# A change to a kernel

A Trainium2 kernel in Tile. Each change is traced through the code before it is run; then its result is given, and at the end why.

## The inputs

From the reference program:

~~~python
D_MODEL = 1024
BATCH = 1
SEQ = 256
DEPTH = 2
CTX_LEN = 256
GRID_W = 64
M_WIDTH = D_MODEL // 2
M_HEAD_DIM = 128
M_HEADS = M_WIDTH // M_HEAD_DIM
N_WIDTH = D_MODEL - M_WIDTH
N_HEAD_DIM = 64
N_HEADS = N_WIDTH // N_HEAD_DIM
MIX_WIDTH = M_WIDTH + N_WIDTH
G_COLS = 4 * M_HEADS
Q_COLS = 2 * M_WIDTH + N_WIDTH
KV_COLS = 2 * M_WIDTH + G_COLS + 2 * N_WIDTH
N_IN = Q_COLS + KV_COLS
CONV_WIDTH = 3
CHUNK = 128
WIN_H = 8
WIN_W = 16
ROPE_AXIS_DIM = M_HEAD_DIM // 2
ROPE_BASE = 10000.0
N_EXPERTS = 16
N_GROUPS = 4
EXPERTS_PER_GROUP = N_EXPERTS // N_GROUPS
TOP_K = 2
MOE_D_FF = 512
NORM_EPS = 1e-6
F_BIAS_LO = 3.0
F_BIAS_HI = 6.0
kernel_name = "hybrid_mlstm_natten_grouped_moe_dit"
_drawn_inputs = setup_inputs
def setup_inputs(seed: int = 0) -> dict:
    key = jax.random.key(seed)
    ks = jax.random.split(key, 24)
    f32 = jnp.float32
    def nrm(k, shape, s):
        return jax.random.normal(k, shape, f32) * s
    gate_base = jnp.concatenate([jnp.zeros((M_HEADS,), f32), jnp.linspace(F_BIAS_LO, F_BIAS_HI, M_HEADS),
                                 jnp.zeros((M_HEADS,), f32), jnp.linspace(F_BIAS_LO, F_BIAS_HI, M_HEADS)])
    return {
        "x": nrm(ks[0], (BATCH, SEQ, D_MODEL), 1.0),
        "c": nrm(ks[1], (BATCH, D_MODEL), 1.0),
        "ctx": nrm(ks[2], (BATCH, CTX_LEN, D_MODEL), 1.0),
        "c_ctx": nrm(ks[3], (D_MODEL,), 1.0),
        "ada_w": nrm(ks[4], (DEPTH, D_MODEL, 6 * D_MODEL), 0.5 * D_MODEL ** -0.5),
        "ada_b": nrm(ks[5], (DEPTH, 6 * D_MODEL), 0.02),
        "norm1_w": 1.0 + nrm(ks[6], (DEPTH, D_MODEL), 0.02),
        "w_in": nrm(ks[7], (DEPTH, D_MODEL, N_IN), D_MODEL ** -0.5),
        "conv_w": nrm(ks[8], (DEPTH, CONV_WIDTH, 2 * M_WIDTH), CONV_WIDTH ** -0.5),
        "conv_b": nrm(ks[9], (DEPTH, 2 * M_WIDTH), 0.02),
        "gate_b": gate_base[None, :] + nrm(ks[10], (DEPTH, G_COLS), 0.1),
        "mnorm_w": 1.0 + nrm(ks[11], (DEPTH, M_WIDTH), 0.02),
        "rpb": nrm(ks[12], (DEPTH, N_HEADS, 2 * WIN_H - 1, 2 * WIN_W - 1), 0.1),
        "w_out": nrm(ks[13], (DEPTH, MIX_WIDTH, D_MODEL), MIX_WIDTH ** -0.5),
        "norm2_w": 1.0 + nrm(ks[14], (DEPTH, D_MODEL), 0.02),
        "router_w": nrm(ks[15], (D_MODEL, N_EXPERTS), D_MODEL ** -0.5),
        "router_b": nrm(ks[16], (N_EXPERTS,), 0.01),
        "exp_w1": nrm(ks[17], (DEPTH, N_EXPERTS, D_MODEL, MOE_D_FF), D_MODEL ** -0.5),
        "exp_w3": nrm(ks[18], (DEPTH, N_EXPERTS, D_MODEL, MOE_D_FF), D_MODEL ** -0.5),
        "exp_w2": nrm(ks[19], (DEPTH, N_EXPERTS, MOE_D_FF, D_MODEL), MOE_D_FF ** -0.5),
        "final_norm_w": 1.0 + nrm(ks[20], (D_MODEL,), 0.02),
    }
def setup_inputs(seed=0):
    import zlib
    import numpy as np
    out = dict(_drawn_inputs(seed))
    spreads = {}
    factors = {'norm1_w': 8.0, 'conv_b': 44.52, 'mnorm_w': 5.593, 'rpb': 8.0, 'final_norm_w': 8.817}
    for name, (base, spread) in spreads.items():
        noise = np.random.default_rng([zlib.crc32(name.encode()), seed]).standard_normal(out[name].shape)
        drawn = base * np.exp(spread * noise) if base else spread * noise
        out[name] = jnp.asarray(drawn.astype(out[name].dtype))
    for name, factor in factors.items():
        out[name] = (out[name] * factor).astype(out[name].dtype)
    return out
~~~

## The kernel

This version passes the check below. Parts that the changes do not touch are left out, as marked.

~~~python
# ... lines 1 to 5 stand in the diff
from concourse import mybir
from concourse.bass import ds
F32 = mybir.dt.float32
F32R = mybir.dt.float32r
BF = mybir.dt.bfloat16
I32 = mybir.dt.int32
AF = mybir.ActivationFunctionType
# ... lines 13 to 16 left out
P = 128
D = 1024
KT = D // P
SEQ = 256
T = 512
DEPTH = 2
NIN = 3600
HM = 4
NE = 16
# ... lines 26 to 29 left out
T2, T4 = 8, 3
# ... lines 31 to 34 left out
def bcast(ap, shape):
    return ap.to_broadcast(shape)
def weave(main, fill, per):
    due = 0.0
    for i, _ in enumerate(main):
        due += per(i) if callable(per) else per
        while due >= 1:
            due -= 1
            if next(fill, None) is None:
                due = -1e9
    for _ in fill:
        pass
def chain(*gens):
    for g in gens:
        for _ in g:
            yield True
def alternate(a, b):
    gens = [a, b]
    while gens:
        g = gens.pop(0)
        if next(g, None):
            gens.append(g)
            yield True
def run(gen):
    for _ in gen:
        pass
class Stream:
# ... lines 62 to 64 left out
    def preload(self, n):
        while n and self.units:
            self.raws.append(self.K.load(self.units.pop(0)))
            n -= 1
    def next(self, ahead=None):
        ahead = self.ahead if ahead is None else ahead
        while len(self.parts) < 1 + ahead and (self.raws or self.units):
            if not self.raws:
                self.preload(1)
            self.parts.append(self.K.split(self.raws[0], 2 * self.q))
            self.q ^= 1
            if not self.q:
                self.raws.pop(0)
        return self.parts.pop(0)
class Kernel:
# ... lines 80 to 84 left out
    def constants(self):
# ... lines 86 to 91 left out
        jp = self.work.tile([P, 512], I32, name="jp", tag="t2", bufs=T2)[:, :P]
        nc.gpsimd.iota(jp, pattern=[[1, P]], base=0, channel_multiplier=-1)
        self.ident = p.tile([P, P], F32, name="ident")
        nc.vector.tensor_scalar(self.ident, jp, 0.0, None, op0=ALU.is_equal)
        self.identb = p.tile([P, P], BF, name="identb")
        nc.vector.tensor_scalar(self.identb, jp, 0.0, None, op0=ALU.is_equal)
# ... lines 98 to 116 left out
        slots = self.work.tile([P, 512], F32, name="slots_f", tag="t2", bufs=T2)[:, :P]
        nc.gpsimd.iota(slots, pattern=[[1, P]], base=0, channel_multiplier=0,
                       allow_small_or_imprecise_dtypes=True)
        self.slots = p.tile([P, P], F32, name="slots")
        nc.vector.tensor_copy(self.slots, slots)
# ... lines 122 to 133 left out
        nc.gpsimd.dma_start(self.rb, bass.AP(tensor=a["router_b"].tensor, offset=a["router_b"].offset,
                                             ap=[[0, P], [1, NE]]))
    def row_bcast(self, name, off, n):
        t = self.a[name].tensor
        return bass.AP(tensor=t, offset=self.a[name].offset + off, ap=[[0, P], [1, n]])
    def load_x(self, g):
        self.nc.sync.dma_start(self.X[:, g], self.a["x" if g > 1 else "ctx"][g % 2 * P:(g % 2 + 1) * P])
    def load(self, src):
        pool = self.raws[self.nraw % len(self.raws)]
        self.nraw += 1
        t = pool.tile([P, 4, 512], F32, name="raw")
        self.nc.sync.dma_start(t, src.rearrange("(k p) n -> p k n", p=P))
        return t
    def split(self, raw, k, n=2):
        pool = self.hilos[self.nhilo % len(self.hilos)]
        self.nhilo += 1
        hi = pool.tile([P, 2, 512], F32R, name="whi")
        lo = pool.tile([P, 2, 512], F32R, name="wlo")
        self.nc.scalar.copy(hi[:, :n], raw[:, k:k + n])
        self.nc.vector.tensor_tensor(lo[:, :n], raw[:, k:k + n], hi[:, :n].bitcast(F32), op=ALU.subtract)
        return hi, lo
    def ps(self, dt=F32):
        return self.psum.tile([P, 512], dt, name="ps")
    def ada_raws(self, l, c):
        w = self.a["ada_w"]
        return [self.load(w[l, h * 512:(h + 1) * 512, c * 512:(c + 1) * 512]) for h in range(2)]
    def ada_bias(self, l, c, n, step):
        src = self.a["ada_b"]
        b = self.work.tile([P, 512], F32, name="abias", bufs=1)
        self.nc.gpsimd.memset(b, 0.0)
        self.nc.sync.dma_start(b[0:2 * n], bass.AP(tensor=src.tensor, offset=src.offset + l * 6 * D + c * 512,
                                                     ap=[[step * 512, n], [0, 2], [1, 512]]))
        return b
    def ada_chunk(self, acc, raws, i, first, last):
        for k in range(KT):
            q = k % 4
            self.nc.tensor.matmul(acc[q * 32:(q + 1) * 32], self.svec[:, k, 30 - 2 * i:62 - 2 * i],
                                  raws[k // 4][:, k % 4, :], start=first and k < 4, stop=last and k >= 4,
                                  tile_position=(0, 32 * q), skip_group_check=True)
    def ada_norm1(self, l, out, raws):
# ... lines 174 to 179 left out
        for half in range(2):
            b = self.ada_bias(l, half, 2, 2)
            acc = self.ps()
            for i in range(2):
                c = 2 * i + half
                self.ada_chunk(acc, raws[c] if c in raws else self.ada_raws(l, c), i, i == 0, i == 1)
                if i == 0:
                    yield True
            part = self.work.tile([P, 512], F32, name="part", tag="t2", bufs=T2)
            nc.vector.tensor_tensor(part, acc, b, op=ALU.add)
            ps = acc
            for j in range(4):
                nc.tensor.matmul(ps[:, 4 * j:4 * j + 4], part[:, j * P:(j + 1) * P], self.selrow[:, 0:4],
# ... lines 193 to 196 left out
            nc.vector.scalar_tensor_tensor(A[:, k:k + 4], p3[:, :, 1], 1.0, bcast(n1[:, k:k + 4, None], [P, 4, 2]),
                                           op0=ALU.add, op1=ALU.mult)
            yield True
    def ada_rows(self, l):
# ... lines 201 to 207 left out
        part = self.work.tile([P, 512], F32, name="part", tag="t2", bufs=T2)
        nc.vector.tensor_tensor(part, acc, b, op=ALU.add)
        ps = acc
        nc.tensor.matmul(ps[:32], self.selrow, part, start=True, stop=True)
        nc.scalar.copy(self.mods[:32], ps[:32])
        nc.vector.tensor_tensor(self.mods[32:64], ps[:32], self.mods[:32].bitcast(F32), op=ALU.subtract)
    def mod_bcast(self, mods, m, half, r):
        j = 2 * (m - 2) + half
        ps = self.ps()
        i = 2 * j + r
        self.nc.tensor.matmul(ps, bcast(self.modselr[:, i:i + 1], [64, P]), mods, start=True, stop=True)
        return ps
    def rstd(self, src, n, width, name):
        nc = self.nc
        ss = self.work.tile([P, 16], F32, name="ss" + name)
        junk = self.work.tile([P, 1024], F32, name="junk", tag="t4", bufs=T4)
        for i in range(n):
            nc.scalar.activation(junk[:, :width], src(i), AF.Square, accum_out=ss[:, i:i + 1])
# ... lines 226 to 229 left out
    def rstd_row(self, g):
        nc = self.nc
        ss = self.work.tile([P, 4], F32, name="n2q", bufs=4)
        junk = self.work.tile([P, 1024], F32, name="junk", tag="t4", bufs=T4)
        for half in range(2):
            s = slice(half * 512, (half + 1) * 512)
            nc.scalar.activation(junk[:, s], self.X[:, g, s], AF.Square, accum_out=ss[:, half:half + 1])
        nc.vector.tensor_scalar(ss[:, 2:3], ss[:, 0:1], 1.0 / D, EPS, op0=ALU.mult, op1=ALU.add)
        nc.vector.scalar_tensor_tensor(ss[:, 2:3], ss[:, 1:2], 1.0 / D, ss[:, 2:3], op0=ALU.mult, op1=ALU.add)
# ... lines 239 to 305 left out
        w = v8(self.raw.tile([P, 4, 512], F32, name="raw"))
        nc.sync.dma_start(w, self.a["w_gates"][l])
        yield True
        hi = v8(self.hilo.tile([P, 2, 512], F32R, name="whi"))
# ... lines 310 to 312 left out
        ps = self.ps()
# ... lines 314 to 320 left out
    def conv(self, l, accs, dst, ctx, k_side):
        nc, w = self.nc, self.work
        g0 = 0 if ctx else 1
        Y = []
        for i, ps in enumerate(accs):
            j = 4 * k_side + i
            src = ps.rearrange("p (g t) -> p g t", g=2)[:, g0:2]
# ... lines 328 to 352 left out
    def gates(self, l, got):
        nc, w, m = self.nc, self.work, self.mix
        ps = got[0]
        gb = w.tile([64, 2], F32, name="gb")
        nc.gpsimd.dma_start(gb, self.a["gate_cols"][l])
        I = w.tile([P, 512], F32, name="gI", tag="t2", bufs=T2)[:64]
# ... lines 359 to 367 left out
        R = 36
        I, Fr = I[:R], Fr[:R]
# ... lines 370 to 433 left out
    def mlstm_head(self, h, lat_only):
# ... lines 435 to 437 left out
        tiles = (2, 3) if lat_only else (0, 1, 2, 3)
# ... lines 439 to 441 left out
        for d in range(2):
# ... lines 443 to 453 left out
            wt = w.tile([P, 4, 1], F32, name="wtok", bufs=4)
# ... lines 455 to 522 left out
    def attention(self, l, tiles, done):
# ... lines 524 to 526 left out
        def scores(g, h):
# ... lines 528 to 531 left out
            if lat and h % 4 == 0:
                self.B = w.tile([P, 64, 4, 4], F32, name="rpbt", tag="t4", bufs=T4)
                src = self.a["rpb_rows"]
# ... lines 535 to 562 left out
        def values(g, h, t):
# ... lines 564 to 571 left out
            if h == 7:
                rs = w.tile([P, 8], F32, name="rs")
                nc.vector.reciprocal(rs, asum)
                no = w.tile([P, 512], F32, name="natt", tag="t2", bufs=T2)
                nc.vector.tensor_tensor(no.rearrange("p (h e) -> p h e", h=8), pO.rearrange("p (h e) -> p h e", h=8),
                                        bcast(rs[:, :, None], [P, 8, 64]), op=ALU.mult)
                later.append((g, no))
        ps, ts, later = {}, {}, []
        for u in range(len(units) + 3):
            if u < len(units):
                ps[u] = scores(*units[u])
            if later:
                done(*later.pop())
# ... lines 585 to 589 left out
        done(*later.pop())
    def transposed(self, src, dst_hi, dst_lo, s, full=None):
        nc = self.nc
        n = src.shape[1] // P
        for kg in range(0, n, 4):
            m = min(4, n - kg)
            pt = self.ps()
            for j in range(m):
                nc.tensor.transpose(pt[:, j * P:(j + 1) * P], src[:, (kg + j) * P:(kg + j + 1) * P], self.ident)
            p3 = pt[:, :m * P].rearrange("p (k t) -> p k t", k=m)
            nc.scalar.copy(dst_hi[:, kg:kg + m, s], p3)
            nc.vector.tensor_tensor(dst_lo[:, kg:kg + m, s], p3, dst_hi[:, kg:kg + m, s].bitcast(F32),
                                    op=ALU.subtract)
    def mixer(self, l):
        nc, tc, a = self.nc, self.tc, self.a
        last = l == DEPTH - 1
        tiles = (2, 3) if last else (0, 1, 2, 3)
        tok = slice(256, 512) if last else slice(0, 512)
        mp = lambda n, side=None: tc.tile_pool(name=f"{n}{l}", bufs=1, side=side, reuse_waits="tile")
        with mp("mixA") as m:
# ... lines 610 to 617 left out
            if l == 0:
                got = []
                st = self.win_stream(l, (C_Q, C_MK, C_MV, C_NQ, C_NK, C_NV, C_MO))
                self.front = got, self.proj_gates(l, got), st
            got, pg, st = self.front
            with tc.tile_pool(name=f"rawF{l}", bufs=2, reuse_waits="tile") as rawF, \
                    tc.tile_pool(name=f"hiloF{l}", bufs=1, reuse_waits="tile") as hiloF:
                self.raws = [self.raw, rawF, self.raw, rawF, self.raw]
                self.hilos = [self.hilo, hiloF, self.hilo]
                with tc.issue_after(self.yread.ins) if l else nullcontext():
                    self.mixer_front(l, got, pg, st, tok)
            self.raws, self.hilos = [self.raw], [self.hilo]
            with mp("mixN") as mn:
                self.mixn = mn
                self.winmask = mn.tile([P, 4, 64], F32, name="winmask")
                nc.gpsimd.dma_start(self.winmask, a["k_win"])
                mnw = mn.tile([P, 512], F32, name="mnw")
# ... lines 635 to 640 left out
                def ev_nq(acc):
                    for i, ps in enumerate(acc):
                        nc.scalar.activation(self.nqT[:, i, tok], ps[:, tok], AF.Copy, scale=0.125)
                def ev_nk(acc):
                    for i, ps in enumerate(acc):
                        nc.vector.tensor_copy(self.nkT[:, i], ps)
# ... lines 647 to 652 stand in the diff
                self.rawB = self.open_right("rawB", l, RAWB)
                self.raws = [self.raw, self.rawB] * 3 + [self.rawB]
                self.nraw = 0
                mt = []
                def head_norm(g):
                    hs = self.hsum[:, g].rearrange("p (h e) -> p h e", h=4)
                    r = self.rstd(lambda i: hs[:, i], 4, 128, "mh")
                    nc.vector.tensor_tensor(hs, hs, bcast(r[:, 0:4, None], [P, 4, P]), op=ALU.mult)
                def ev_mo(g, ps):
                    t = self.work.tile([P, 512], F32, name="mot", tag="t2", bufs=T2)
# ... lines 663 to 665 left out
                def mo():
                    proj = self.proj_tok(st, tiles, ev_mo)
                    next(proj)
# ... lines 669 to 671 left out
                    for _ in proj:
                        yield True
                    mt.extend((m.tile([P, KT, 512], F32R, name="hh"), m.tile([P, KT, 512], F32R, name="hl")))
                    for g in tiles:
                        self.transposed(self.hsum[:, g], mt[0][:, 0:4], mt[1][:, 0:4], slice(g * P, (g + 1) * P))
                        yield True
                def natt_done(g, no):
                    self.dump(f"mix{l}_{g}", no)
                    s = slice(g * P, (g + 1) * P)
                    self.transposed(no, mt[0][:, 4:8], mt[1][:, 4:8], s)
                fill = alternate(self.ada_rows(l), mo())
                self.fill, self.ada_next = iter(()), {}
                if not last:
                    self.fill = self.ada_norm1(l + 1, self.ada_out, self.ada_next)
                    fill = chain(fill, itertools.islice(self.fill, 2))
                weave(self.attention(l, tiles, natt_done), fill,
                      lambda i: 1 if i < 11 else 0.7 if last else 0.5)
            self.moeA = self.open_right("moeA", l, 1)
# ... lines 690 to 694 left out
    def mixer_front(self, l, got, pg, st, tok):
# ... lines 696 to 715 left out
        if l == 0:
# ... lines 717 to 724 left out
            R = {0: self.ada_raws(0, 0)}
# ... lines 726 to 758 left out
        rows = False
        for _ in q:
            rows = rows or next(gates) == "rows"
        for i, _ in enumerate(k):
            if i == 0:
                next(convs[0])
            for _ in range(l + 1):
                rows = rows or next(gates) == "rows"
        while not rows:
            rows = next(gates) == "rows"
        for i, _ in enumerate(v):
# ... lines 770 to 776 left out
    def next_front(self, l):
        got = []
        st = self.win_stream(l, (C_Q, C_MK, C_MV, C_NQ, C_NK, C_NV, C_MO))
        st.preload(1)
        self.front = got, self.proj_gates(l, got), st
    def out_proj(self, l, tiles, mh, ml, pool):
# ... lines 783 to 792 left out
        def add(half, g, acc):
            t = self.work.tile([P, 512], F32, name="ypr", tag="t2", bufs=T2)
            nc.vector.tensor_tensor(t, acc, mb[int(g < 2)], op=ALU.mult)
            x = self.X[:, g, half * 512:(half + 1) * 512]
            nc.vector.tensor_tensor(x, x, t, op=ALU.add)
        def square(half, g):
            junk = self.work.tile([P, 512], F32, name="junk2", tag="t2", bufs=T2)
            nc.scalar.activation(junk, self.X[:, g, half * 512:(half + 1) * 512], AF.Square,
                                 accum_out=self.ss2[:, half, g:g + 1])
        st.preload(4)
        kinds = sorted({int(g < 2) for g in tiles})
        mb = {}
        def mod2(half):
            for r in kinds:
                mb[r] = pool.tile([P, 512], F32, name=f"mb{r}")
                nc.scalar.copy(mb[r], self.mod_bcast(self.mods, 2, half, r))
        acc = None
        for k2 in range(4):
            part = st.next()
# ... lines 812 to 819 left out
        parts = [st.next() for _ in range(4)]
# ... lines 821 to 826 left out
        for n, g in enumerate(tiles):
# ... lines 828 to 842 left out
    def open_right(self, name, l, bufs):
        p = self.tc.tile_pool(name=f"{name}{l}", bufs=bufs, side="right", reuse_waits="tile")
        self.right.append(p)
        return p.__enter__()
# ... lines 847 to 852 stand in the diff
        kinds = (0,) if l else (1, 0)
        self.ss2 = m.tile([P, 2, 4], F32, name="ss2")
        self.r2 = m.tile([P, 4], F32, name="rstd2")
        self.logits = m.tile([P, 4, NE], F32, name="logits")
        self.A2 = {r: self.X[:, 0] if l else m.tile([P, D], F32, name=f"A2{r}") for r in kinds}
        self.S2 = {r: self.X[:, 1] if l else m.tile([P, D], F32, name=f"S2{r}") for r in kinds}
        if l:
            self.h2h = m.tile([P, nt, D], F32R, name="h2h")
# ... lines 861 to 867 stand in the diff
            nc.gpsimd.dma_start(self.A2[r], self.row_bcast("norm2_w", l * D, D))
        cols = self.ps()
        for b in range(4):
            nc.tensor.matmul(cols[:, b * 16:b * 16 + 16], self.mods[:, b * P:(b + 1) * P], self.modselr, start=True,
# ... lines 872 to 875 left out
        for half in range(2):
            k = slice(half * 4, half * 4 + 4)
            i = 2 * half
            nc.vector.tensor_copy(S[:, k], c3[:, :, 4 + i:6 + i])
            nc.vector.scalar_tensor_tensor(A[:, k], c3[:, :, 8 + i:10 + i], 1.0, bcast(n2[:, k, None], [P, 4, 2]),
                                           op0=ALU.add, op1=ALU.mult)
        self.rwA = {}
        for r in kinds:
            self.rwA[r] = m.tile([P, KT, 32], F32, name=f"rwA{r}")
            nc.vector.tensor_tensor(self.rwA[r], self.rw, bcast(A[:, :, r:r + 1], [P, KT, 32]), op=ALU.mult)
# ... lines 886 to 891 left out
        for r in range(2):
            nc.tensor.matmul(cols[:, 128 + r * NE:128 + (r + 1) * NE], bcast(part[:, r:r + 1], [P, P]),
# ... lines 894 to 896 left out
    def norm2_mods(self, r):
        nc = self.nc
        for half in range(2):
            s = slice(half * 512, (half + 1) * 512)
            nc.vector.scalar_tensor_tensor(self.A2[r][:, s], self.mod_bcast(self.mods, 4, half, r), 1.0,
                                           self.A2[r][:, s], op0=ALU.add, op1=ALU.mult)
            nc.scalar.copy(self.S2[r][:, s], self.mod_bcast(self.mods, 3, half, r))
    def norm2_logits(self, l, g, square=None):
# ... lines 905 to 907 left out
        for kg in range(2):
            pt = self.ps()
            for j in range(4):
                k = kg * 4 + j
                nc.tensor.transpose(pt[:, j * P:(j + 1) * P], self.X[:, g, k * P:(k + 1) * P], self.ident)
            hT.append(w.tile([P, 4, P], F32, name="h2T", tag="t2", bufs=T2))
            self.turned = (nc.scalar.copy if kg else nc.vector.tensor_copy)(hT[kg], pt.rearrange("p (k t) -> p k t", k=4))
# ... lines 915 to 917 left out
        nc.vector.tensor_scalar(q[:, 0:1], self.ss2[:, 0, g:g + 1], 1.0 / D, EPS, op0=ALU.mult, op1=ALU.add)
        nc.vector.scalar_tensor_tensor(q[:, 1:2], self.ss2[:, 1, g:g + 1], 1.0 / D, q[:, 0:1], op0=ALU.mult, op1=ALU.add)
# ... lines 920 to 925 left out
        part = w.tile([P, 512], F32, name="lpart", tag="t2", bufs=T2)[:, :P]
# ... lines 927 to 931 left out
    def norm2_rows(self, l, g):
        nc, w = self.nc, self.work
        r, i = int(g < 2), g - 2 if l else g
        h2 = w.tile([P, D], F32, name="h2", tag="t4", bufs=T4)
        for half in range(2):
            s = slice(half * 512, (half + 1) * 512)
            nc.vector.scalar_tensor_tensor(h2[:, s], self.X[:, g, s], self.r2[:, g:g + 1], self.A2[r][:, s], op0=ALU.mult,
                                           op1=ALU.mult)
            (nc.vector if half else nc.gpsimd).tensor_tensor(h2[:, s], h2[:, s], self.S2[r][:, s], op=ALU.add)
        if l:
            nc.scalar.copy(self.h2h[:, i], h2)
            nc.vector.tensor_tensor(self.h2l[:, i], h2, self.h2h[:, i].bitcast(F32), op=ALU.subtract)
        else:
            nc.sync.dma_start(self.hd[i * P:(i + 1) * P], h2)
    def weights(self, l):
        w13 = lambda e, h: [self.a[n][l, e, h * 512:(h + 1) * 512, :] for n in ("exp_w1", "exp_w3")] if e < NE else []
        yield from w13(0, 0)
        yield from w13(0, 1)
        for e in range(NE):
            yield from w13(e + 1, 0)
            for h in range(2):
                yield self.a["exp_w2"][l, e, :, h * 512:(h + 1) * 512]
            yield from w13(e + 1, 1)
    def prefetch(self, n):
        while len(self.loaded) < n:
            u = next(self.units, None)
            if u is None:
                break
            self.loaded.append(self.load(u))
    def take(self, n):
        self.prefetch(n)
        u, self.loaded = self.loaded[:n], self.loaded[n:]
        return u
    def moe(self, l):
        nc, tc, a = self.nc, self.tc, self.a
        tiles = (2, 3) if l else (0, 1, 2, 3)
        nt = len(tiles)
        with tc.tile_pool(name=f"moe{l}", bufs=1, reuse_waits="tile") as m, \
                tc.tile_pool(name=f"moe2{l}", bufs=2, reuse_waits="tile") as m2, \
                tc.tile_pool(name=f"raw{l}", bufs=RAW2, reuse_waits="tile") as raw2, \
                tc.tile_pool(name=f"hilo{l}", bufs=HILO2, reuse_waits="tile") as hilo2:
            self.m, self.m2 = m, m2
            self.raws = [self.rawB] * RAWB + [self.raw] * RAW + [raw2] * RAW2
            self.hilos = [self.hilo] * 2 + [hilo2] * HILO2
            self.nraw = self.nhilo = 0
            self.units, self.loaded = self.weights(l), []
            self.prefetch(len(self.raws))
            with tc.issue_after(self.scored.ins):
                next(self.fill, None)
            R = self.route(l, self.logits[:, :nt], nt)
            self.mb5, self.side = {}, []
            def mod5():
                for r in ((0,) if l else (1, 0)):
                    self.mb5[r] = self.X[:, 0] if l else self.moeA.tile([P, D], F32, name="S20" if r else "S21")
                    for half in range(2):
                        nc.scalar.copy(self.mb5[r][:, half * 512:(half + 1) * 512],
                                       self.mod_bcast(self.mods, 5, half, r))
            if l:
                self.experts_groups(l, nt, R, mod5)
                self.final()
                self.overflow_groups(l, nt, R)
# ... lines 993 to 1012 stand in the diff
    def route(self, l, lg, nt):
        nc, m, w = self.nc, self.m, self.work
        V = nc.vector
        sh = [P, nt, NE]
        t = lambda name, shape=sh: m.tile(shape, F32, name=name)
        col = lambda ap, n=NE: bcast(ap[:, :, None], [P, nt, n])
        mx, sm = t("r_mx", [P, nt]), t("r_sm", [P, nt])
        sc, sel = t("r_sc"), t("r_sel")
        V.tensor_reduce(mx, lg, axis=AX.X, op=ALU.max)
        V.tensor_tensor(sc, lg, col(mx), op=ALU.subtract)
        nc.scalar.activation(sc, sc, AF.Exp)
        V.tensor_reduce(sm, sc, axis=AX.X, op=ALU.add)
        V.reciprocal(sm, sm)
        V.tensor_tensor(sc, sc, col(sm), op=ALU.mult)
        V.tensor_tensor(sel, sc, bcast(self.rb[:, None, :], sh), op=ALU.add)
# ... lines 1028 to 1033 left out
        V.tensor_reduce(gs.rearrange("p t g -> p (t g)"), pr, axis=AX.X, op=ALU.max)
        V.tensor_reduce(mx, gs, axis=AX.X, op=ALU.max)
        V.tensor_tensor(key[:, :, :4], gs, col(mx, 4), op=ALU.is_equal)
        V.tensor_tensor(key[:, :, :4], key[:, :, :4], bcast(self.rank16[:, None, 0:4], [P, nt, 4]), op=ALU.mult)
        V.tensor_reduce(k1, key[:, :, :4], axis=AX.X, op=ALU.max)
        V.tensor_tensor(gs, key[:, :, :4], col(k1, 4), op=ALU.is_equal)
        sm4, low = t("r_sm4"), t("r_low", [P, nt, 4])
        o, b4 = sm4.rearrange("p t (g e) -> p (t g) e", g=4), [P, nt * 4, 4]
        V.tensor_scalar(low, gs, 1.0, -NEG, op0=ALU.subtract, op1=ALU.mult)
        V.tensor_tensor(o, s4, bcast(gs.rearrange("p t g -> p (t g)")[:, :, None], b4), op=ALU.mult)
        V.tensor_tensor(o, o, bcast(low.rearrange("p t g -> p (t g)")[:, :, None], b4), op=ALU.add)
        O = t("r_o", [P, 2, nt, NE])
        for c in range(2):
            V.tensor_reduce(mx, sm4, axis=AX.X, op=ALU.max)
            V.tensor_tensor(key, sm4, col(mx), op=ALU.is_equal)
            V.tensor_tensor(key, key, bcast(self.rank16[:, None, :], sh), op=ALU.mult)
            V.tensor_reduce(k1, key, axis=AX.X, op=ALU.max)
            V.tensor_tensor(O[:, c], key, col(k1), op=ALU.is_equal)
# ... lines 1052 to 1059 left out
        both, wt = t("r_both", [P, 2, nt * NE]), t("r_wt", [P, 2, nt])
# ... lines 1061 to 1075 left out
        slot = t("r_slot", [P, 2, nt])
# ... lines 1077 to 1088 left out
        return dict(slot=slot, val=val, cnt=cnt)
# ... lines 1090 to 1104 left out
    def route_groups(self, nt, gs, O, wt, key, pp):
# ... lines 1106 to 1111 left out
        V.tensor_reduce(cm, pp[:, 128:132], axis=AX.X, op=ALU.max)
# ... lines 1113 to 1115 left out
        for i in range(2):
            V.tensor_tensor(key, O[:, i], bcast(wt[:, i, :, None], [P, nt, NE]), op=ALU.mult)
# ... lines 1118 to 1122 left out
    def dispatch(self, nt, R, rnd, tag):
        nc, m = self.nc, self.m
        pd = self.ps()
        n = 0
        for c in range(2):
            slot = R["slot"][:, c]
            if rnd:
                less = m.tile([P, nt], F32, name="less")
                nc.vector.tensor_scalar(less, slot, float(rnd * P), None, op0=ALU.subtract)
                slot = less
            oh = self.work.tile([P, nt, P], F32R, name="oh", tag="t2", bufs=T2)
            nc.vector.tensor_tensor(oh, bcast(self.slots[:, None, :], [P, nt, P]), bcast(slot[:, :, None], [P, nt, P]),
                                    op=ALU.is_equal)
            for i in range(nt):
                mm = nc.tensor.matmul(pd[:, :4 * NE], oh[:, i], R["val"][:, i, c].rearrange("p f e -> p (f e)"),
                                      start=n == 0, stop=n == 2 * nt - 1)
                n += 1
        self.routed_mm = mm
        d = m.tile([P, 4, NE], F32, name="disp" + tag)
        nc.vector.tensor_copy(d, pd[:, :4 * NE].rearrange("p (f e) -> p f e", f=4))
        z = m.tile([P, 2, NE], F32, name="dispz" + tag)
        nc.vector.tensor_scalar(z, d[:, 0:2], 0.0, float(BIG), op0=ALU.is_equal, op1=ALU.mult)
        idx = m.tile([P, 2, NE], I32, name="idx" + tag)
# ... lines 1146 to 1152 stand in the diff
                                          bounds_check=ntok - 1, oob_is_err=False)
    def scatter(self, yd, idx, ntok, src):
        s = self.nc.gpsimd.indirect_dma_start(out=yd, out_offset=bass.IndirectOffsetOnAxis(ap=idx, axis=0),
                                              in_=src, in_offset=None, bounds_check=2 * ntok - 1, oob_is_err=False)
        return s
    def expert_in(self, x, acc):
# ... lines 1159 to 1161 left out
        for h in range(2):
            w13 = self.take(2)
            for q in range(2):
                for i, ps in enumerate(acc):
# ... lines 1166 to 1173 left out
    def expert_act(self, acc, gate):
        nc, m2 = self.nc, self.m2
        s = self.work.tile([P, FF], F32, name="s1", tag="t2", bufs=T2)
# ... lines 1177 to 1180 left out
        self.transposed(s, ah, al, slice(0, P))
        return ah, al
    def expert_out(self, aT, py, start, stop):
# ... lines 1184 to 1186 left out
        for half in range(2):
            for k2 in range(2):
                hi, lo = self.split(w2[half], k2 * 2)
                for kk in range(2):
                    k = k2 * 2 + kk
                    nc.tensor.matmul(py[half], ah[:, k], hi[:, kk], start=start and k == 0, stop=False)
                    nc.tensor.matmul(py[half], al[:, k], hi[:, kk], start=False, stop=False)
                    nc.tensor.matmul(py[half], ah[:, k], lo[:, kk], start=False, stop=stop and k == 3)
                self.aside()
    def aside(self):
        if self.side and next(self.side[0], None) is None:
            self.side.pop(0)
    def pipeline(self, x_of, gate_of, done, per):
        gens, accs = {}, {}
        def begin(e):
            accs[e] = []
            gens[e] = self.expert_in(x_of(e), accs[e])
            next(gens[e])
        begin(0)
        run(gens[0])
        for e in range(NE):
            if e + 1 < NE:
                begin(e + 1)
            aT = self.expert_act(accs[e], gate_of(e))
            if e % per == 0:
                py = [self.ps(), self.ps()]
            self.expert_out(aT, py, e % per == 0, e % per == per - 1)
            if e + 1 < NE:
                run(gens[e + 1])
            if e % per == per - 1:
                done(e, py)
# ... lines 1218 to 1224 stand in the diff
        scats = []
        gat = lambda e: self.gather(hd, idx[:, 0, e:e + 1], ntok, XG[e % 3]) if e < NE else None
        gat(0)
# ... lines 1228 to 1233 stand in the diff
            xl = m2.tile([P, KT, P], F32R, name="xl")
            self.transposed(XG[e % 3], xh, xl, slice(0, P))
            return xh, xl
# ... lines 1237 to 1242 stand in the diff
            sc = self.scatter(yd, idx[:, 1, e:e + 1], ntok, y)
# ... lines 1244 to 1251 stand in the diff
        def group(g):
            oh = m2.tile([P, nt, P], F32R, name="goh")
            for i in range(nt):
                self.routed = nc.vector.tensor_scalar(oh[:, i], self.slots, R["sg"][:, i, g:g + 1], None,
                                                      op0=ALU.is_equal)
# ... lines 1257 to 1259 left out
            for kg in range(2):
                for src, dst in ((self.h2h, xh), (self.h2l, xl)):
                    ps = self.ps()
                    for j in range(4):
                        k = kg * 4 + j
                        for i in range(nt):
                            nc.tensor.matmul(ps[:, j * P:(j + 1) * P], src[:, i, k * P:(k + 1) * P], oh[:, i],
                                             start=i == 0, stop=i == nt - 1, skip_group_check=True)
                    p3 = ps.rearrange("p (k t) -> p k t", k=4)
                    (nc.scalar.copy if dst is xh else nc.vector.tensor_copy)(dst[:, kg * 4:kg * 4 + 4], p3)
# ... lines 1270 to 1278 left out
            oht = m2.tile([P, nt, P], F32R, name="goht")
            nc.scalar.copy(oht, ps[:, :nt * P].rearrange("p (i t) -> p i t", i=nt))
            G[g] = (xh, xl), gate, oht
        def combine(g, py):
            oht = G[g][2]
            yh = self.work.tile([P, D], F32R, name="gyh", tag="t4", bufs=T4)
            yl = self.work.tile([P, D], F32R, name="gyl", tag="t4", bufs=T4)
            for half in range(2):
                s = slice(half * 512, (half + 1) * 512)
                t = self.work.tile([P, 512], F32, name="y5", tag="t2", bufs=T2)
                nc.vector.tensor_tensor(t, py[half], self.mb5[0][:, s], op=ALU.mult)
                nc.scalar.copy(yh[:, s], t)
                nc.vector.tensor_tensor(yl[:, s], t, yh[:, s].bitcast(F32), op=ALU.subtract)
                if half == 0:
                    yield True
            for half in range(2):
                s = slice(half * 512, (half + 1) * 512)
                for i in range(nt):
                    yield True
                    ps = self.ps()
                    nc.tensor.matmul(ps, oht[:, i], yh[:, s], start=True, stop=False)
                    nc.tensor.matmul(ps, oht[:, i], yl[:, s], start=False, stop=True)
                    nc.vector.tensor_tensor(self.X[:, i + 2, s], self.X[:, i + 2, s], ps, op=ALU.add)
        def x_of(e):
# ... lines 1303 to 1310 left out
        def done(e, py):
# ... lines 1312 to 1316 left out
        with self.tc.issue_after(self.routed.ins), self.tc.issue_after(self.turned.ins):
            self.pipeline(x_of, lambda e: G[e // 4][1][:, e % 4:e % 4 + 1], done, 4)
    def add_mod5(self, y, g, half):
        nc = self.nc
        s = slice(half * 512, (half + 1) * 512)
        t = self.work.tile([P, 512], F32, name="y5", tag="t2", bufs=T2)
        nc.vector.tensor_tensor(t, y, self.mb5[int(g < 2)][:, s], op=ALU.mult)
        nc.vector.tensor_tensor(self.X[:, g, s], self.X[:, g, s], t, op=ALU.add)
    def overflow_expert(self, l, e, src, idx, ntok, gate):
        nc, m, m2, a = self.nc, self.m, self.m2, self.a
        xg = self.work.tile([P, D], F32, name="oxg", tag="t4", bufs=T4)
        nc.gpsimd.memset(xg, 0.0)
        self.gather(src, idx, ntok, xg)
        xT = self.work.tile([P, KT, P], F32, name="oxT", tag="t4", bufs=T4)
# ... lines 1331 to 1337 left out
        for n in ("exp_w1", "exp_w3"):
            ps = self.ps()
            for k in range(KT):
                wt = self.work.tile([P, 512], F32, name="ow", tag="t2", bufs=T2)
                nc.sync.dma_start(wt, a[n][l, ds(e, 1), k * P:(k + 1) * P, :].rearrange("o p f -> (o p) f"))
                nc.tensor.matmul(ps, xT[:, k], wt, start=k == 0, stop=k == KT - 1)
            hps.append(ps)
        s = self.work.tile([P, FF], F32, name="os", tag="t2", bufs=T2)
# ... lines 1346 to 1350 left out
        aT = self.work.tile([P, 4, P], F32, name="oaT", tag="t2", bufs=T2)
        nc.vector.tensor_copy(aT, pt.rearrange("p (k t) -> p k t", k=4))
        y = self.work.tile([P, D], F32, name="oy", tag="t4", bufs=T4)
        for half in range(2):
            ps = self.ps()
            for k in range(4):
                wt = self.work.tile([P, 512], F32, name="ow", tag="t2", bufs=T2)
                nc.sync.dma_start(wt, a["exp_w2"][l, ds(e, 1), k * P:(k + 1) * P,
                                                  half * 512:(half + 1) * 512].rearrange("o p f -> (o p) f"))
                nc.tensor.matmul(ps, aT[:, k], wt, start=k == 0, stop=k == 3)
            nc.scalar.copy(y[:, half * 512:(half + 1) * 512], ps)
        return y
    def overflow(self, l, nt, R, hd, yd):
        nc, tc, m = self.nc, self.tc, self.m
        ntok = nt * P
# ... lines 1366 to 1372 stand in the diff
                tab = self.dram.tile([NE, P, 3], F32, name="otab")
                nc.sync.dma_start(tab.rearrange("e p f -> p e f"), f)
                with tc.For_i(0, NE) as e:
                    c = m.tile([P, 3], F32, name="oc")
                    nc.sync.dma_start(c, tab[ds(e, 1)].rearrange("o p f -> (o p) f"))
                    ci = m.tile([P, 2], I32, name="oci")
                    nc.vector.tensor_copy(ci, c[:, 0:2])
                    y = self.overflow_expert(l, e, hd, ci[:, 0:1], ntok, c[:, 2:3])
                    self.scatter(yd, ci[:, 1:2], ntok, y)
    def overflow_groups(self, l, nt, R):
# ... lines 1383 to 1385 left out
        with tc.If(v > P):
            hd = self.dram.tile([ntok, D], F32, name="ghd")
            yd = self.dram.tile([4 * ntok, D], F32, name="gyd")
            for i in range(nt):
                h2 = self.work.tile([P, D], F32, name="oh2", tag="t4", bufs=T4)
                nc.vector.tensor_tensor(h2, self.h2h[:, i].bitcast(F32), self.h2l[:, i].bitcast(F32), op=ALU.add)
                nc.sync.dma_start(hd[i * P:(i + 1) * P], h2)
            z = self.work.tile([P, D], F32, name="oz", tag="t4", bufs=T4)
            nc.vector.memset(z, 0.0)
            for i in range(4 * nt):
                nc.sync.dma_start(yd[i * P:(i + 1) * P], z)
            slot = m.tile([P, nt], F32, name="g_slot")
            nc.vector.tensor_reduce(slot, R["sg"], axis=AX.X, op=ALU.max)
            val = m.tile([P, nt, 4 + NE], F32, name="g_val")
            nc.vector.tensor_tensor(val[:, :, 0:4], R["gs"], bcast(self.tokp[:, :nt, None], [P, nt, 4]), op=ALU.mult)
            nc.vector.tensor_copy(val[:, :, 4:], R["gate"])
            for rnd in range(1, nt):
                pd = self.ps()
                for i in range(nt):
                    oh = m2.tile([P, P], F32, name="ooh")
                    nc.vector.tensor_scalar(oh, self.slots, float(rnd * P), slot[:, i:i + 1], op0=ALU.add,
                                            op1=ALU.is_equal)
# ... lines 1408 to 1410 left out
                nc.vector.tensor_scalar(z4, pd[:, 0:4], 0.0, float(BIG), op0=ALU.is_equal, op1=ALU.mult)
                nc.vector.scalar_tensor_tensor(z4, pd[:, 0:4], -1.0, z4, op0=ALU.add, op1=ALU.add)
                for e in range(4):
                    nc.vector.tensor_copy(f[:, :, e, 0], z4)
                    nc.vector.tensor_scalar(f[:, :, e, 1], z4, float(e * ntok), None, op0=ALU.add)
                nc.vector.tensor_copy(f[:, :, :, 2], pd[:, 4:20].rearrange("p (g e) -> p g e", g=4))
                tab = self.dram.tile([NE, P, 3], F32, name="gtab")
# ... lines 1418 to 1446 left out
    def build(self):
        nc, tc, a = self.nc, self.tc, self.a
        with tc.tile_pool(name="pers", bufs=1) as self.pers, \
                tc.tile_pool(name="raw", bufs=RAW) as self.raw, \
                tc.tile_pool(name="hilo", bufs=2) as self.hilo, \
                tc.tile_pool(name="work", bufs=2) as self.work, \
                tc.tile_pool(name="psum", bufs=8, space=PSUM) as self.psum, \
                tc.tile_pool(name="dram", bufs=1, space=DRAM) as self.dram:
            self.raws, self.hilos = [self.raw], [self.hilo]
            self.nraw = self.nhilo = 0
            self.X = self.pers.tile([P, 4, D], F32, name="X")
# ... lines 1458 to 1538 left out
~~~

## The check

Each version is built for the chip and then run in the instruction-level simulator with its race detector on. The run must end, and the outputs must be finite and agree with the reference within bounds. A version can fail by a data race, a semaphore race, a deadlock, NaN or inf, wrong values, a read of memory that it has not written, or a refusal by the build. The simulator fills memory that was never written with NaN and refuses most reads of bytes that still belong to an earlier tile. Tile gives a tile its slot at its first write; tiles of one tag take their slots in the order in which the code first writes them, while other ready work may be reordered; a deadlock over slots is found when the kernel is built.

## Change 1, to the kernel above

~~~diff
--- before.py
+++ after.py
@@ -1,5 +1,5 @@
 import itertools
-from contextlib import nullcontext
+from contextlib import ExitStack, nullcontext
 import numpy as np
 import concourse.bass as bass
 import concourse.tile as tile
@@ -647,6 +647,8 @@
                 fill = chain(self.proj_T(st, tok, ev_nq), self.proj_T(st, slice(0, 512), ev_nk),
                              self.proj_tok(st, range(4), lambda g, ps: nc.scalar.copy(self.nv[:, g], ps)))
                 st.ahead = 0
+                if not last:
+                    self.zero_rows()
                 weave(chain(*[self.mlstm_head(h, last) for h in range(4)]), fill, 12 / 20)
                 self.dump(f"qT{l}", self.qT); self.dump(f"kT{l}", self.kT); self.dump(f"hsum{l}", self.hsum)
                 mbp.__exit__(None, None, None)
@@ -847,6 +849,13 @@
     def close_right(self):
         while self.right:
             self.right.pop().__exit__(None, None, None)
+    def zero_rows(self):
+        nc = self.nc
+        self.yd = self.dram.tile([2 * T, D], F32, name="yd")
+        z = self.work.tile([P, 512], F32, name="oz", tag="t2", bufs=T2)
+        nc.gpsimd.memset(z, 0.0)
+        for i in range(0, 2 * T, P):
+            nc.sync.dma_start(self.yd[i:i + P].rearrange("p (c n) -> p c n", c=2), bcast(z[:, None, :], [P, 2, 512]))
     def norm2_cols(self, l, tiles):
         nc, m = self.nc, self.moeA
         nt = len(tiles)
@@ -861,7 +870,6 @@
             self.h2l = m.tile([P, nt, D], F32R, name="h2l")
         else:
             self.hd = self.dram.tile([nt * P, D], F32, name="hd")
-            self.yd = self.dram.tile([2 * nt * P, D], F32, name="yd")
         n2 = m.tile([P, KT], F32, name="n2w")
         nc.sync.dma_start(n2, self.a["norm2_cols"][l])
         for r in kinds:
@@ -993,20 +1001,9 @@
             else:
                 self.experts(l, nt, R, self.hd, self.yd, mod5)
                 self.raws = [self.raw]
-                self.next_front(l + 1)
-                self.overflow(l, nt, R, self.hd, self.yd)
-                for i, g in ((2, 2), (3, 3), (0, 0), (1, 1)):
-                    y = self.rawB.tile([P, 4, 512], F32, name="raw").rearrange("p (c h) n -> p c (h n)", c=2)
-                    self.yread = nc.sync.dma_start(y, self.yd.rearrange("(c i p) d -> i p c d", c=2, p=P)[i])
-                    for half in range(2):
-                        s = slice(half * 512, (half + 1) * 512)
-                        (nc.gpsimd if half else nc.vector).tensor_tensor(y[:, 0, s], y[:, 0, s], y[:, 1, s], op=ALU.add)
-                        nc.vector.tensor_tensor(y[:, 0, s], y[:, 0, s], self.mb5[int(g < 2)][:, s], op=ALU.mult)
-                        nc.vector.tensor_tensor(self.X[:, g, s], self.X[:, g, s], y[:, 0, s], op=ALU.add)
-                    if i == 3:
-                        with tc.issue_after(self.yread.ins):
-                            self.front[2].preload(1)
                 with tc.issue_after(self.yread.ins):
+                    self.next_front(l + 1)
+                    self.front[2].preload(1)
                     next(self.front[1])
             self.raws, self.hilos = [self.raw], [self.hilo]
         self.close_right()
@@ -1146,7 +1143,7 @@
         self.routed = nc.vector.scalar_tensor_tensor(idx, d[:, 0:2], -1.0, z, op0=ALU.add, op1=ALU.add)
         wt = m.tile([P, NE], F32, name="dispw" + tag)
         nc.vector.tensor_tensor(wt, d[:, 2], d[:, 3], op=ALU.add)
-        return wt, idx
+        return wt, idx, d[:, 0]
     def gather(self, hd, idx, ntok, dst):
         return self.nc.gpsimd.indirect_dma_start(out=dst, out_offset=None, in_=hd,
                                           in_offset=bass.IndirectOffsetOnAxis(ap=idx, axis=0),
@@ -1218,7 +1215,7 @@
     def experts(self, l, nt, R, hd, yd, mod5):
         nc, tc, m, m2 = self.nc, self.tc, self.m, self.m2
         ntok = nt * P
-        d, idx = self.dispatch(nt, R, 0, "")
+        d, idx, tok1 = self.dispatch(nt, R, 0, "")
         XG = [self.moeA.tile([P, D], F32, name=n) for n in ("A20", "S20", "A21")]
         for x in XG:
             nc.gpsimd.memset(x, 0.0)
@@ -1228,6 +1225,8 @@
         gat(1)
         with tc.issue_after(self.routed_mm.ins), tc.issue_after(self.routed.ins):
             run(self.fill)
+        oht = m.tile([P, nt, P], F32R, name="oht")
+        Y = {}
         def x_of(e):
             gat(e + 2)
             xh = m2.tile([P, KT, P], F32R, name="xh")
@@ -1237,6 +1236,11 @@
         def done(e, py):
             if e == NE - 3:
                 mod5()
+                for i in range(nt):
+                    nc.vector.tensor_scalar(oht[:, i], self.slots, float(1 + i * P), tok1[:, NE - 1:NE], op0=ALU.add,
+                                            op1=ALU.is_equal)
+            if e == NE - 1:
+                return combine(py)
             y = self.work.tile([P, D], F32, name="y", tag="t4", bufs=T4)
             for half in range(2):
                 nc.scalar.copy(y[:, half * 512:(half + 1) * 512], py[half])
@@ -1244,8 +1248,62 @@
             for o in scats:
                 self.tc.declare_no_dep(sc.ins, o.ins, reason="other rows")
             scats.append(sc)
-        with self.tc.issue_after(self.routed.ins), self.tc.issue_after(self.turned.ins):
-            self.pipeline(x_of, lambda e: d[:, e:e + 1], done, 1)
+            if e == 0:
+                held.close()
+                self.overflow(l, nt, R, hd, yd)
+            if e == NE - 2:
+                self.prefetch(2)
+                for g in (2, 3):
+                    read(g)
+                for g in (2, 3):
+                    for half in range(2):
+                        s = slice(half * 512, (half + 1) * 512)
+                        y = Y[g][:, 0, s]
+                        (nc.gpsimd if half else nc.vector).tensor_tensor(y, y, Y[g][:, 1, s], op=ALU.add)
+                        nc.vector.tensor_tensor(y, y, self.mb5[0][:, s], op=ALU.mult)
+                        nc.vector.tensor_tensor(self.X[:, g, s], self.X[:, g, s], y, op=ALU.add)
+                for g in (0, 1):
+                    read(g)
+                    for half in range(2):
+                        s = slice(half * 512, (half + 1) * 512)
+                        y = Y[g][:, 0, s]
+                        nc.gpsimd.tensor_tensor(y, y, Y[g][:, 1, s], op=ALU.add)
+        def read(g):
+            Y[g] = self.rawB.tile([P, 4, 512], F32, name="raw").rearrange("p (c h) n -> p c (h n)", c=2)
+            self.yread = nc.sync.dma_start(Y[g], yd.rearrange("(c i p) d -> i p c d", c=2, p=P)[g])
+        def combine(py):
+            yh = self.work.tile([P, D], F32R, name="yh", tag="t4", bufs=T4)
+            yl = self.work.tile([P, D], F32R, name="yl", tag="t4", bufs=T4)
+            def rows(g, s):
+                ps = self.ps()
+                nc.tensor.matmul(ps, oht[:, g], yh[:, s], start=True, stop=False)
+                nc.tensor.matmul(ps, oht[:, g], yl[:, s], start=False, stop=True)
+                return ps
+            for half in range(2):
+                s = slice(half * 512, (half + 1) * 512)
+                t = self.work.tile([P, 512], F32, name="y5", tag="t2", bufs=T2)
+                nc.vector.tensor_tensor(t, py[half], self.mb5[0][:, s], op=ALU.mult)
+                nc.scalar.copy(yh[:, s], t)
+                nc.vector.tensor_tensor(yl[:, s], t, yh[:, s].bitcast(F32), op=ALU.subtract)
+                for g in (2, 3):
+                    nc.vector.tensor_tensor(self.X[:, g, s], self.X[:, g, s], rows(g, s), op=ALU.add)
+            yh = self.work.tile([P, D], F32R, name="yh", tag="t4", bufs=T4)
+            yl = self.moeA.tile([P, D], F32R, name="A20")
+            for half in range(2):
+                s = slice(half * 512, (half + 1) * 512)
+                nc.scalar.copy(yh[:, s], py[half])
+                nc.vector.tensor_tensor(yl[:, s], py[half], yh[:, s].bitcast(F32), op=ALU.subtract)
+            for g in (0, 1):
+                for half in range(2):
+                    s = slice(half * 512, (half + 1) * 512)
+                    y = Y[g][:, 0, s]
+                    nc.vector.tensor_tensor(y, y, rows(g, s), op=ALU.add)
+                    (nc.vector if half else nc.gpsimd).tensor_tensor(y, y, self.mb5[1][:, s], op=ALU.mult)
+                    (nc.vector if half else nc.gpsimd).tensor_tensor(self.X[:, g, s], self.X[:, g, s], y, op=ALU.add)
+        held = ExitStack()
+        for i in (self.routed, self.turned):
+            held.enter_context(tc.issue_after(i.ins))
+        self.pipeline(x_of, lambda e: d[:, e:e + 1], done, 1)
     def experts_groups(self, l, nt, R, mod5):
         nc, m, m2 = self.nc, self.m, self.m2
         G = {}
@@ -1366,7 +1424,7 @@
         v = nc.values_load(R["cnt"][0:1, 0:1], min_val=0, max_val=ntok)
         with tc.If(v > P):
             for rnd in range(1, nt):
-                d, idx = self.dispatch(nt, R, rnd, "o")
+                d, idx, _ = self.dispatch(nt, R, rnd, "o")
                 f = m.tile([P, NE, 3], F32, name="of")
                 nc.vector.tensor_copy(f[:, :, 0:2], idx.rearrange("p f e -> p e f"))
                 nc.vector.tensor_copy(f[:, :, 2], d)
~~~

### Trace

1. The hunks, in order.
- Import: adds `ExitStack`.
- `mixer`: calls `zero_rows()` in layer 0, before the mLSTM weave.
- `zero_rows`: DRAM `yd` [1024, 1024], tile `oz` (tag t2), one memset, 8 sync DMAs.
- `norm2_cols`: the `yd` allocation is removed.
- `moe`: `overflow` and the four readbacks leave; `next_front`, preload and `next(front[1])` go under `issue_after(yread)`.
- `dispatch`: also returns `d[:, 0]` as `tok1`.
- `experts`: new `oht` in pool `m`; `done` builds `oht` at e=13, runs `overflow` at e=0, reads `yd` at e=14, calls `combine` at e=15. Touches `rawB` tag "raw", t4, t2, moeA tag "A20", PSUM tag "ps".
- `overflow`: unpacks three values.

2. `zero_rows`. T=512 gives rows 0, 128, ..., 896, each 128 rows, so all 1024 rows are covered. Source `bcast(z[:, None, :], [P, 2, 512])` repeats 512 columns twice; the Trainium skill page "DMA: Bandwidth & Descriptors" allows a repeating source and forbids only a destination that names an element twice. Destination "p (c n) -> p c n" names each element once. Dtypes are F32 on both sides, so the sync queue needs no cast. `z` is written by `nc.gpsimd.memset(z, 0.0)` before the DMAs read it. Expert 15 is no longer scattered, so its rows of `yd` are read as these zeros.

3. `oht`. `idx = d[:, 0:2] - 1 + z`, so `d[:, 0]` holds token+1, and 0 for an empty slot. `oht[p, i, j] = (j + 1 + 128 i == tok1[p, 15])`. Slot p with token 300: tok1=301, i=2, j=44. An empty slot never matches, since j+1+128i is at least 1. `matmul(ps, oht[:, g], yh)` contracts over slots and puts rows at token j of tile g. `hd` row i*128 holds tile g=i in layer 0, so the index agrees. Tag "disp" is distinct from "dispo", so `tok1` survives the overflow dispatch. Both `oht` and `yh` are F32R in SBUF, the output is one bank of 512 columns.

4. `yd` ordering. The scatter of e=0 is traced, then the `If` block. Later scatters drop dependences only on entries of `scats`: `declare_no_dep(sc.ins, o.ins, reason="other rows")`. The overflow scatters and the zero fill are not in `scats`, so those edges remain, and `read(g)` depends on the writers of `yd`. Overflow handles slots at 128 and above, including expert 15's, and those rows arrive through `read`. No row is counted twice: round-0 rows of expert 15 stay zero in `yd`.

5. PSUM count at the moved `overflow`. Does the pool of 8 still suffice when the `If` opens inside `done(0, py)`? Trip e=0 of `pipeline`: `accs[0]` is consumed by `expert_act`, the transpose tile is copied out, `py` is copied into `y` before the call. `begin(1)` and `run(gens[1])` have filled `accs[1]`, which is read only by `expert_act` at e=1, after the block. `overflow_expert` walks `for n in ("exp_w1", "exp_w3")`, and `take(2)` feeds `enumerate(acc)`, so two banks stay held. Inside the block at most `pd`, two `hps`, `pt` and one `ps` per half are needed, and `pd` is copied out early. A count of free banks alone is 6, which is enough.

6. The count is not the whole rule: tiles of one tag take slots in write order, and an `If` is scheduled as a discrete unit. Tag "ps" is shared between `accs[1]`, live across the block, and the block's own tiles. Per round the block makes `pd`, xT transposes (lines left out), two `hps`, `pt`, two halves: at least 6, three rounds give 18 or more. If slots come from a free pool, six slots cycle and no tile needs the two held ones. The passing code already has `self.raw` tiles from `next_front` live across this block, but the block allocates no "raw" tile, so it says nothing about shared tags. In the old position no "ps" tile was live. With allocation at first write from free slots, the cycle does not form; the slot rule across a block boundary is not printed.

7. t4 at e=0 (T4=3). `y` is released after its scatter. The block uses `oxg`, `oxT`, `oy`: three slots, with `oxg` dead before `oy`. `y` is traced before the block and its scatter waits only on the zero fill and earlier copies, so it frees. t2 holds nothing across the block after `run(self.fill)`.

8. `rawB` at e=14. Units: 4 + 16×2 + 15×4 − 4... counted directly: 32 w2 halves plus 64 w13 halves, 96 in all. At `done(14)` expert 15's w13 has been taken by `run(gens[15])`; only its two w2 units (94, 95) remain, and `self.prefetch(2)` issues them before `read`. `self.raws` rotates `rawB`×RAWB, `raw`×RAW, `raw2`×RAW2; these constants are left out. If units 94 or 95 sit in `rawB`, they hold slots until `expert_out(15)`, which does not depend on `Y`. Reads 2 and 3 then wait at worst for it. `Y[2]`, `Y[3]` die in `done(14)`; `Y[0]`, `Y[1]` live until `combine`, which needs RAWB of at least 2. The mixer list `[raw, rawB] * 3 + [rawB]` names `rawB` four times, which fits several buffers. The w2 loads are traced before the reads on the sync queue.

9. Queue cycles at e=14. The vector ops on `Y[2]`, `Y[3]` precede `expert_act(15)` in trace order. They wait for `read`, which may wait for a `rawB` slot. A cycle needs units 94/95 to fill `rawB` while vector is stuck; Tile gives slots at first write and may reorder ready work, so the splits for expert 15 can run first. With RAWB near 4 two slots are free at once.

10. `combine` slots. t4: first `yh`, `yl`, second `yh`: three, with `y` of e=14 freed after its scatter, which precedes `read`. Second `yl` takes moeA tag "A20", bufs 1, held by `XG[0]`. Its last reader is `transposed(XG[15 % 3])` in `x_of(15)`, traced in trip 14, so the slot frees. `mb5` uses "S20" and "S21": at e=13, `x_of(13)` has read `XG[1]`, `gat(16)` is None, so "S20" is free. `mb5[1]` is "S20", `mb5[0]` "S21", both written by `mod5()` before e=14. PSUM: `py` two banks plus `rows` tiles.

11. Operands. `tensor_tensor(t, py[half], mb5)`, `X + rows`, `y + rows`: one PSUM input each, on vector. GpSimd ops touch `y`, `mb5`, `X`, all SBUF. The closure `rows` sees the rebound `yh`, `yl`, intended for g in (0, 1). Values: tiles 2, 3 get Y·mb5[0] at e=14 and (py·mb5[0]) scattered at e=15; tiles 0, 1 get (Y + rows)·mb5[1]. Both match `mb5[int(g < 2)]`. `py` carries the gate through `expert_act`.

12. `held.close()` ends both `issue_after` contexts before the `If`. `oht` adds 2 KiB per partition in pool `m`; the total cannot be formed.

13. Weighing. No fault is certain from the printed lines. Possible ones: a slot deadlock from "ps" tiles live across the `If` (step 6), or SBUF space for `oht`. The riskiest new access is the read of expert 15's rows of `yd`, closed by the zero-fill loop in `zero_rows`. The forecast is a pass.

Verdict before the run: it passes the check (chance of passing: 62 in 100).

### Result

The version deadlocked.

~~~text
DeadlockException: Deadlock detected!
Tile raw_4494 (needed by I-4495, InstDMACopy from kernel.py::145) is waiting for a slot of tag 'raw' (without tag= or offset=, a tile's tag is its name) of pool 'raw' (bufs=3); all of that tag's slots are held by raw_4208, raw_4250, raw_4252.
Tile raw_4554 (needed by I-4555, InstDMACopy from kernel.py::145) is waiting for a slot of tag 'raw' (without tag= or offset=, a tile's tag is its name) of pool 'raw0' (bufs=2); all of that tag's slots are held by raw_4321, raw_4323.
Tile whi_4182 (needed by I-4184, InstTensorCopy from kernel.py::152) is waiting for a slot of tag 'whi' (without tag= or offset=, a tile's tag is its name) of pool 'hilo0' (bufs=1); all of that tag's slots are held by whi_4152.
Tile whi_4210 (needed by I-4212, InstTensorCopy from kernel.py::152) is waiting for a slot of tag 'whi' (without tag= or offset=, a tile's tag is its name) of pool 'hilo' (bufs=2); all of that tag's slots are held by whi_4162, whi_4172.
Tile ps_3659 (needed by I-3658, BassTileConditionalBlock from kernel.py::1425) is waiting for a slot of tag 'ps' (without tag= or offset=, a tile's tag is its name) of pool 'psum' (bufs=8); only 2 of that tag's slots are held (by ps_3500, ps_3501), but this control-flow block can't start until as many are free as its body uses.
Tile raw_4423 (needed by I-4424, InstDMACopy from kernel.py::145) is waiting for a slot of tag 'raw' (without tag= or offset=, a tile's tag is its name) of pool 'rawB0' (bufs=4); all of that tag's slots are held by raw_4150, raw_4206, raw_4379, raw_4381.
If the tiles on a line above must be live at the same time, raise bufs= for their tag or give some of them another tag.
  line 1593, in kernel: with tile.TileContext(nc, schedule_with_timeline_sim=True) as tc:
~~~

## Trying a fix

The "ps" line is the root: block I-3658 cannot start until as many slots are free as its body uses; ps_3500 and ps_3501 hold 2 of 8, so the body counts at least 7, beyond step 5's six. `pipeline` calls `begin(1)` and `run(gens[1])` before `done(0, py)`, where the change put `self.overflow`. The held pair is therefore likely `accs[1]`, released only by `expert_act` at e=1, whose own t2 tile must by tag order follow the t2 tiles that the block writes: a cycle. The raw and whi lines are later loads and splits stalled behind it. One repair is a place with no "ps" tile live across the `If`. Inside `pipeline` some `accs` is always live, so the place is just before it, after `run(self.fill)`. `dispatch` in `overflow` rebinds `self.routed`, so the issue points must be saved first.

~~~diff
--- before.py
+++ after.py
@@ -1251,5 +1251,4 @@
             if e == 0:
                 held.close()
-                self.overflow(l, nt, R, hd, yd)
             if e == NE - 2:
                 self.prefetch(2)
@@ -1301,6 +1300,8 @@
                     (nc.vector if half else nc.gpsimd).tensor_tensor(y, y, self.mb5[1][:, s], op=ALU.mult)
                     (nc.vector if half else nc.gpsimd).tensor_tensor(self.X[:, g, s], self.X[:, g, s], y, op=ALU.add)
+        after = (self.routed, self.turned)
+        self.overflow(l, nt, R, hd, yd)
         held = ExitStack()
-        for i in (self.routed, self.turned):
+        for i in after:
             held.enter_context(tc.issue_after(i.ins))
         self.pipeline(x_of, lambda e: d[:, e:e + 1], done, 1)
~~~

Before `pipeline` the fill is exhausted and no `accs` or `py` exists, so all eight "ps" slots can come free for the block. Prefetched raw tiles live across it, but its printed body takes none. The zero fill precedes the overflow scatters, and the ordinary ones keep their edges to them. New risks are issue edges that reach back over the `If`, and faults in `read` or `combine` that the deadlock hid. A pass is more likely than not. Chance of passing: 73 in 100.

The patched version passed the check.

The run confirms that the deadlock is gone and that no hidden fault fails the check; it was not run on a chip. The patch cures the fault and gives up expert 0's work ahead of the block. It agrees with the held pair being `accs[1]` but does not single it out, and the lines that allocate those tiles are left out. Letting `begin(1)` follow `done(0, py)` would also leave no accumulator live across the block; that was not run. "Inside `pipeline` some `accs` is always live" is too wide: at `done(15, py)` none is, since `if e + 1 < NE` begins no other.

## Why change 1 failed

The deciding rule comes from the message: a conditional block "can't start until as many are free as its body uses", counted per tag. In the passing kernel the same block ran after `self.experts` returned, with every accumulator read, so no tile's reader stood behind a block that waited for that tile's slot.

On a chip. The build stops while the instructions are being ordered, so no program exists and nothing reaches a chip.

The trace in hindsight. Step 6 reached the place and closed it wrongly: "With allocation at first write from free slots, the cycle does not form". It assumed that a conditional block takes slots one tile at a time, in the same step that says the slot rule across a block boundary is not printed. Step 5's "A count of free banks alone is 6, which is enough" compared the block's peak of live tiles with the free slots, not what the block claims at entry.

The warning was in step 6's own facts: two "ps" tiles live across a discrete block, a body that makes more "ps" tiles than 6, and none live in the old position. Step 13 listed this deadlock as possible and still forecast a pass.

Step 6's "at least 6" per round counts `pt`, whose allocation is left out; five are printed, 15 over three rounds. Step 8's scratch sum 4 + 16×2 + 15×4 − 4 is 92; the correct total, 96, has no − 4. The patched version moves only the call of `overflow` and saves the two issue points first; the zero fill, the reads of `yd` and `combine` passed as the change wrote them.

To carry over. When a control-flow block such as `tc.If` is added or moved, list the tiles written before it and read after it whose tag the body also allocates.
